# A change to a kernel

A Trainium2 kernel in raw Bass. Each change is traced through the code before it is run; then its result is given, and at the end why.

## The inputs

From the reference program:

~~~python
D_MODEL = 2048
BATCH = 1
SEQ = 512
DEPTH = 1
HEAD_DIM = D_MODEL // 16
N_HEADS_MOBA = 6
N_HEADS_FOX = 6
N_HEADS_MEM = 4
W_MOBA = N_HEADS_MOBA * HEAD_DIM
W_FOX = N_HEADS_FOX * HEAD_DIM
W_MEM = N_HEADS_MEM * HEAD_DIM
MIX_WIDTH = W_MOBA + W_FOX + W_MEM
IN_WIDTH = 4 * W_MOBA + 4 * W_FOX + N_HEADS_FOX + 2 * W_MEM
N_MEM = 256
MOBA_BLOCK = 256
MOBA_TOPK = 3
MOBA_Q_CHUNK = 16
FOX_Q_BLOCK = 128
T5_BUCKETS = 32
T5_MAX_DIST = 128
EPS = 1e-6
NEG = -1e30
kernel_name = "hybrid_moba_fox_memory_parallel_heads"
_drawn_inputs = setup_inputs
def setup_inputs(seed: int = 0) -> dict:
    key = jax.random.key(seed)
    ks = jax.random.split(key, 11)
    f32 = jnp.float32
    x = jax.random.normal(ks[0], (BATCH, SEQ, D_MODEL), f32)
    mem = jax.random.normal(ks[1], (BATCH, N_MEM, D_MODEL), f32)
    w_in = jax.random.normal(ks[2], (DEPTH, D_MODEL, IN_WIDTH), f32) * D_MODEL ** -0.5
    b_forget = 2.0 + 0.5 * jax.random.normal(ks[3], (DEPTH, N_HEADS_FOX), f32)
    w_mem_kv = jax.random.normal(ks[4], (DEPTH, D_MODEL, 2 * W_MEM), f32) * D_MODEL ** -0.5
    w_out = jax.random.normal(ks[5], (DEPTH, MIX_WIDTH, D_MODEL), f32) * MIX_WIDTH ** -0.5
    g_pre = 1.0 + 0.1 * jax.random.normal(ks[6], (DEPTH, D_MODEL), f32)
    g_post = 1.0 + 0.1 * jax.random.normal(ks[7], (DEPTH, D_MODEL), f32)
    g_mem = 1.0 + 0.1 * jax.random.normal(ks[8], (DEPTH, D_MODEL), f32)
    rel_bias = 0.5 * jax.random.normal(ks[9], (N_HEADS_MOBA, T5_BUCKETS), f32)
    return {"x": x, "mem": mem, "w_in": w_in, "b_forget": b_forget, "w_mem_kv": w_mem_kv,
            "w_out": w_out, "g_pre": g_pre, "g_post": g_post, "g_mem": g_mem,
            "rel_bias": rel_bias}
def setup_inputs(seed=0):
    import zlib
    import numpy as np
    out = dict(_drawn_inputs(seed))
    spreads = {}
    factors = {'g_mem': 2.897}
    for name, (base, spread) in spreads.items():
        noise = np.random.default_rng([zlib.crc32(name.encode()), seed]).standard_normal(out[name].shape)
        drawn = base * np.exp(spread * noise) if base else spread * noise
        out[name] = jnp.asarray(drawn.astype(out[name].dtype))
    for name, factor in factors.items():
        out[name] = (out[name] * factor).astype(out[name].dtype)
    return out
~~~

## The kernel

This version passes the check below. Parts that the changes do not touch are left out, as marked.

~~~python
import math
from contextlib import ExitStack
import numpy as np
import concourse.bass as bass
from concourse import mybir
F32 = mybir.dt.float32
F32R = mybir.dt.float32r
BF16 = mybir.dt.bfloat16
ALU = mybir.AluOpType
ACTF = mybir.ActivationFunctionType
AX_X = mybir.AxisListType.X
P = 128
D = 2048
S = 512
T2 = S // 2
KT = D // P
KH = KT // 2
QB = S // P
NMEM = 256
MB = NMEM // P
DH = 128
NA, NB, NM = 6, 6, 4
# ... lines 23 to 30 left out
TABLE = 640
# ... lines 32 to 38 left out
STRIPS_MEM = 2 * NM
# ... lines 40 to 46 left out
SUBS = KH // 2
TILES = MB + QB
LAST_TILE = NAB - 1 - KH
TOK_A, TOK_B, TOK_C, TOK_D, TOK_E, TOK_F, TOK_G = range(7)
R11, R21, R22, R12 = range(4)
WHOLE = {TOK_A: 0, TOK_D: 1, TOK_F: 2}
# ... lines 53 to 59 stand in the diff
LOAD_DURING = {1: 2, 2: 3, 3: 4, 4: 5}
SQUARE_DURING = {0: 2, 1: 3, 2: 4, 3: 5}
SCALE_DURING = {1: 2, 2: 3, 3: 4, 4: 5}
TURN_DURING = {3: (1, 0), 4: (1, 1), 5: (2, 0), 6: (2, 1)}
TURNS = 8 * TILES // 2
# ... lines 65 to 123 left out
def build(nc, x, mem, w_in, b_forget, w_mem_kv, w_out, g_pre, g_post, g_mem, rel_bias, buckets, out):
    ctx = ExitStack()
    with ctx:
        base = [(nc.sbuf_base + 31) // 32 * 32]
        def place(name, shape, dt, at=None):
            off = base[0] if at is None else at
            t = nc.alloc_sbuf_tensor_at(name, shape, dt, offset=off)
            if at is None:
                base[0] = off + (4 * int(np.prod(shape[1:])) + 31) // 32 * 32
            return t, off
        tok, tok_at = place("tok", [P, 3, 2, KH, T2], F32R)
# ... lines 135 to 141 left out
        ybuf, _ = place("ybuf", [P, S], F32)
        prob, prob_at = place("prob", [P, 2, S], F32)
        pT, pT_at = place("pT", [P, 2, QB, S], F32R)
# ... lines 145 to 147 left out
        vT, vT_at = place("vT", [P, S], F32)
        _, spare_at = place("spare", [P, T2], F32)
        one_six, _ = place("one_six", [P, T2], F32)
        five, _ = place("five", [P, T2], F32)
        last_two, _ = place("last_two", [P, T2], F32)
        ident, _ = place("ident", [P, P], F32)
        mask, _ = place("mask", [P, P], F32)
        eps, _ = place("eps", [P, 1], F32)
        gains, _ = place("gains", [P, 2, KT], F32)
        gains_neg, _ = place("gains_neg", [P, KT], F32)
        relT, _ = place("relT", [BUCKETS + 1, NA], F32)
        bfor, _ = place("bfor", [NB, 1], F32)
        wf_raw, _ = place("wf_raw", [P, KT, NB], F32)
        wf_sum, _ = place("wf_sum", [P, KH, NB], F32)
        sq, _ = place("sq", [P, 8], F32)
        part, _ = place("part", [P, QB, OCH], F32)
        stat, _ = place("stat", [P, 6, 8], F32)
        negmax, _ = place("negmax", [P, QB], F32)
        rowmax, _ = place("rowmax", [P, QB], F32)
        rowsum, _ = place("rowsum", [P, QB], F32)
        rinv, _ = place("rinv", [P, QB], F32)
        stage, _ = place("stage", [P, 4, D], F32, at=ws_at)
        memT, _ = place("memT", [P, 2, KT, NMEM], F32R, at=tok_hi_at)
        tok_f32, _ = place("tok_f32", [P, 4, KH, T2], F32, at=tok_lo_at)
        pT_mem, _ = place("pT_mem", [P, 2, MB, S], F32R, at=pT_at)
        kmv, kmv_at = place("kmv", [P, 4 * NM, NMEM], F32R, at=pT_at + 4 * 2 * MB * S)
        waste, _ = place("waste", [P, D], BF16, at=kmv_at + 4 * 8 * NMEM)
        waste_mem, _ = place("waste_mem", [P, D], BF16, at=kmv_at + 4 * 12 * NMEM)
        rstd_mem, _ = place("rstd_mem", [P, NMEM], F32, at=sm_at)
        rstd_diag, _ = place("rstd_diag", [P, MB, P], F32, at=sm_at + 4 * NMEM)
        k_mem, _ = place("k_mem", [P, NMEM], F32, at=bias_low_at)
        gain_rows, _ = place("gain_rows", [KT, 2, P], F32, at=bias_low_at + 4 * NMEM)
        ones, _ = place("ones", [P, P], F32, at=bias_low_at + 4 * 2 * NMEM)
        wf, _ = place("wf", [P, 4, KH, 38], F32R, at=vT_at + 4 * NMEM)
        hot, _ = place("hot", [BUCKETS + 1, TABLE], F32, at=tok_at + 4 * 2 * 2 * KH * T2)
        table, _ = place("table", [NA, TABLE], F32, at=prob_at)
        fbuf, _ = place("fbuf", [NB, 4, S], F32, at=sm_at)
        whole_f32, _ = place("whole_f32", [P, 3, 2, KH, T2], F32, at=tok_at)
        first_w = [sums[:, 2], sums[:, 1], sums[:, 0], place("first_w3", [P, PW], F32, at=q_at)[0][:]]
        other_w = [raw[:, 4], raw[:, 5], place("other_w2", [P, PW], F32, at=kv_at)[0][:],
                   place("other_w3", [P, PW], F32, at=sm_at)[0][:]]
        extra, _ = place("extra", [P, 2, PW], F32R, at=raw_at + 4 * 4 * PW)
        out_five, _ = place("out_five", [P, 2, S], F32, at=kv_at + 4 * 2 * S)
        out_six, _ = place("out_six", [P, 2, S], F32, at=vT_at)
        waste_o, _ = place("waste_o", [P, S], BF16, at=sm_at + 4 * PW)
        gpost, _ = place("gpost", [P, D], F32, at=gate_at)
# ... lines 194 to 200 left out
        def token_f32(i):
            return tok_f32[:, LATE[i]] if i in LATE else whole_f32[:, WHOLE[i], 1]
# ... lines 203 to 212 left out
        table_banks = [(c_ps, 0, S), (e_ps, S, TABLE)]
        f_ps = pt_ps[0]
# ... lines 215 to 250 left out
        used = sem("used")
# ... lines 252 to 256 left out
        bank_turned = sem("bank_turned")
        bank_hi = sem("bank_hi")
        bank_taken = sem("bank_taken")
        late_f32 = sem("late_f32")
        late_hi = sem("late_hi")
        late_ready = sem("late_ready")
# ... lines 263 to 270 left out
        table_made = sem("table_made")
        table_copied = sem("table_copied")
        wf_cleared = sem("wf_cleared")
        wf_hi = sem("wf_hi")
        wf_ready = sem("wf_ready")
        f_done = sem("f_done")
        f_low = sem("f_low")
        f_z = sem("f_z")
# ... lines 279 to 287 left out
        six_taken = sem("six_taken")
# ... lines 289 to 370 left out
        def product_done(engine, g, i, b):
            if b == 0:
                engine.wait_ge(half_done, OUT_PRODUCTS.index((g, i)) + 1)
# ... lines 374 to 382 left out
        def _(sp):
            def load_tile(t):
                if t == 4:
                    sp.wait_ge(bank_turned, 8)
# ... lines 387 to 407 left out
            for t in range(STRIPS_MEM):
# ... lines 409 to 414 left out
                if t == 2:
# ... lines 416 to 420 left out
                    sp.dma_start(wf_raw[:], w_in_v[:, :, COL_F:COL_F + NB]).then_inc(forget_landed, 16)
# ... lines 422 to 433 left out
            for p in range(PAIRS):
# ... lines 435 to 438 left out
                if p == NM + 1:
                    sp.wait_ge(f_scan, 1)
                    sp.dma_start(negc_dram, fbuf[:, 1, :]).then_inc(negc_stored, 16)
# ... lines 442 to 447 left out
                if p == 0:
                    sp.wait_ge(table_copied, 2)
                    sp.dma_start(table_dram, table[:]).then_inc(table_stored, 16)
# ... lines 451 to 458 left out
            def load_first(g, j):
# ... lines 460 to 465 left out
                elif j == 2:
                    sp.wait_ge(lo_done, operand(last_pair, TOK_F) + 1)
# ... lines 468 to 470 left out
            def load_other(g, j):
                if g > 0:
                    sp.wait_ge(lo_done, out_operand((g - 1, TOK_F, j)) + 1)
# ... lines 474 to 536 left out
            sp.wait_ge(used, product_end(1, TOK_B))
# ... lines 538 to 541 left out
            sp.wait_ge(used, product_end(1, TOK_C))
# ... lines 543 to 552 left out
        def _(pe):
# ... lines 554 to 559 left out
            def strip(t, between):
                if t >= 2:
                    pe.wait_ge(mem_free, t - 1)
                for half in range(2):
                    pe.wait_ge(lo_done, 2 * t + half + 1)
# ... lines 565 to 570 stand in the diff
                    if half == 0:
                        between()
            def product(p, i):
                bank = {TOK_B: e_ps, TOK_F: e_ps, TOK_D: c_ps}.get(i, d_ps[p % 2])
                if i == TOK_A and p >= 2:
                    second_taken(pe, p - 2)
                if i == TOK_B and p == 0:
                    pe.wait_ge(v_ready, NM)
                if i == TOK_B and p >= 1:
# ... lines 580 to 588 left out
                if p == 0 and i in LATE:
                    pe.wait_ge(late_ready, LATE_ORDER.index(i) + 1)
# ... lines 591 to 597 left out
            def turn_tiles(pair, half):
                for b in range(4 * half, 4 * half + 4):
                    n = 8 * pair + b
                    if b % 4 == 0:
                        for i in range(2):
                            if pair == 0:
                                pe.wait_ge(mem_landed[i][half], 16)
                            else:
                                pe.wait_ge(tile_scaled, 2 * (pair - 1) + i + 1)
                    if pair == 0 and b == 7:
                        pe.wait_ge(bank_taken, 1)
                    if n >= 12:
                        pe.wait_ge(bank_taken, n - 3)
                    for j in range(2):
                        kt = 2 * b + j
# ... lines 613 to 615 left out
                    last.then_inc(bank_turned, 1)
# ... lines 617 to 653 left out
            def turn_probs(head, g):
                if head.memory:
                    blocks = [(qb, kb) for kb in range(MB) for qb in (2 * g, 2 * g + 1)]
                    if head.m == 0:
                        pe.wait_ge(f_z, 1)
# ... lines 659 to 670 left out
            def prob_times_v(head):
                pe.wait_ge(pt_ready, head.pt + (2 if head.memory else 3))
                pe.wait_ge(v_ready, head.v + 1)
                bank = pt_ps[0]
# ... lines 675 to 687 left out
            def make_tables():
                pe.wait_ge(mask_row_ready, 1)
                pe.wait_ge(rel_landed, 32)
                for bank, lo_, hi_ in table_banks:
                    pe.matmul(bank[0:NA, 0:hi_ - lo_], relT[:], hot[:, lo_:hi_], start=True, stop=True
                              ).then_inc(table_made, 1)
# ... lines 694 to 703 left out
            turn_tiles(0, 0)
            turn_tiles(0, 1)
            def spread_rstd():
# ... lines 707 to 720 stand in the diff
                    make_tables()
                if t == NM + 1:
# ... lines 723 to 729 stand in the diff
                for k in range(KH):
                    for h in range(2):
                        last = pe.matmul(f_ps[0:38, cols], wf[:, which, k], halves[h][:, k], start=first and k + h == 0,
                                         stop=final and k == KH - 1 and h == 1, skip_group_check=True)
                return last
# ... lines 735 to 745 stand in the diff
                    return
                if head.memory:
                    if i == 0:
# ... lines 749 to 766 left out
                        turn_probs(head, 2)
                    if i == 4:
                        prob_times_v(head)
# ... lines 770 to 775 stand in the diff
                hi, lo = token_operand(i)
                cols = slice(P * b, P * (b + 1))
                for e in range(2):
                    k = 2 * j + e
                    last = three(bank[b][:], (hi[:, k, cols], lo[:, k, cols]), (w[:, 0, e], w[:, 1, e]),
                                 i in (TOK_A, TOK_B) and k == 0, k == KH - 1)
                return last
            def before_block(g, i, b):
# ... lines 784 to 793 left out
                if i == TOK_B and g == 1:
                    pe.wait_ge(o_gained, result_count(0, TOK_F, b))
# ... lines 796 to 803 left out
            for n, (g, i, j) in enumerate(STEPS):
                bank = {TOK_D: out_c, TOK_B: out_e, TOK_F: out_e}.get(i, out_d[g])
# ... lines 806 to 846 left out
        def _(act):
            def hi(n, dst, src):
                act.activation(dst, src, ACTF.Copy).then_inc(hi_done, 1)
# ... lines 850 to 865 left out
            def hi_out(step):
# ... lines 867 to 876 left out
                if step == STEPS[-1]:
                    act.wait_ge(lo_done, out_operand((g, TOK_F, 1)) + 1)
# ... lines 879 to 891 left out
            def hi_memory(b0, b1):
                for b in range(b0, b1):
                    act.wait_ge(bank_turned, b + 1)
                    for j in range(2):
                        kt = 2 * b + j
                        last = act.activation(memT[:, 0, kt], turn_ps(0, b)[:, T2 * j:T2 * (j + 1)],
                                              ACTF.Copy, scale=gains[:, 0, kt:kt + 1])
                    last.then_inc(bank_hi, 1)
            def take_tokens(pair, half):
                for b in range(4 * half, 4 * half + 4):
                    act.wait_ge(bank_turned, 8 * pair + b + 1)
                    for j in range(2):
                        kt = 2 * b + j
                        k = kt % KH
                        src = turn_ps(pair, b)[:, T2 * j:T2 * (j + 1)]
                        g, g_neg = gains[:, 1, kt:kt + 1], gains_neg[:, kt:kt + 1]
                        if (pair, half) == (1, 0):
                            act.activation(tok[:, WHOLE[TOK_A], 0, k], src, ACTF.Copy, scale=g_neg)
                            last = act.activation(token_f32(TOK_B)[:, k], src, ACTF.Copy, scale=g)
                        elif (pair, half) == (1, 1):
                            act.activation(tok[:, WHOLE[TOK_D], 0, k], src, ACTF.Copy, scale=g)
                            last = act.activation(token_f32(TOK_G)[:, k], src, ACTF.Copy, scale=g)
# ... lines 914 to 927 stand in the diff
                if i in (TOK_A, TOK_B, TOK_C):
                    act.wait_ge(used, operand(p, i) + 1)
                if i == TOK_A:
                    if p > 0:
                        first_taken(act, p - 1, 0)
                    act.activation(c_ps[:, 0:T2], d, ACTF.Copy, scale=-1.0).then_inc(c_seeded, 1)
                if i == TOK_B:
                    if p > 0:
                        act.wait_ge(last_two_ready, p)
                    act.activation(five[:], e_ps[:, 0:T2], ACTF.Copy, scale=-1.0).then_inc(five_taken, 1)
                if i == TOK_C:
                    if p > 0:
                        act.wait_ge(e_less_six, p)
                    act.activation(one_six[:], d, ACTF.Copy).then_inc(six_taken, 1)
            def first_strip(p, i):
                half, bank = (0, c_ps) if i == TOK_D else (1, e_ps)
                cols = slice(T2 * half, T2 * (half + 1))
                act.wait_ge(used, operand(p, i) + 1)
                if p >= NM and (p - NM) % 2:
# ... lines 947 to 949 left out
                    act.activation(vT[:, cols], bank[:, 0:T2], ACTF.Copy).then_inc(v_copied, 1)
# ... lines 951 to 954 left out
                act.activation(q[:, 0, cols], bank[:, 0:T2], ACTF.Copy, scale=SCALE).then_inc(q_hi, 1)
            def second_strip(p, i):
# ... lines 957 to 964 left out
                if p >= NM and (p - NM) % 2 == 0:
                    if late:
                        act.wait_ge(scores_done, ABHead((p - NM) // 2).scores)
                    act.activation(kv[:, cols], src, ACTF.Copy).then_inc(k_hi, 1)
# ... lines 969 to 972 left out
                act.activation(gate[:, cols], src, ACTF.Tanh, scale=0.5).then_inc(gate_tanh, 1)
            def hi_v(count, dst, src):
                act.wait_ge(v_turned, count + 1)
                act.activation(dst, src, ACTF.Copy).then_inc(v_hi, 1)
# ... lines 977 to 994 left out
            def normalise(head, pair):
                act.wait_ge(rinv_ready, 2 * head.hh + pair + 1)
                for qb in (2 * pair, 2 * pair + 1):
# ... lines 998 to 1001 left out
                    act.activation(part_, part_, ACTF.Copy, scale=rinv[:, qb:qb + 1]).then_inc(prob_ready, 1)
# ... lines 1003 to 1021 left out
            for t in range(STRIPS_MEM):
                def hi_next(half):
                    if t + 1 < STRIPS_MEM:
                        hi_mem(2 * (t + 1) + half)
                    else:
                        hi_operand(0, half)
                hi_next(0)
                if 1 <= t <= NM:
# ... lines 1030 to 1035 stand in the diff
                    squares(0)
                    act.wait_ge(mem_squared, 1)
                    root(1, 0, MB)
# ... lines 1039 to 1047 left out
                if t == 5:
                    act.wait_ge(forget_landed, 32)
                    act.wait_ge(wf_cleared, 2)
                    act.activation(wf[:, 0, :, 0:NB], wf_raw[:, 0:KH], ACTF.Copy, scale=-1.0)
# ... lines 1052 to 1066 stand in the diff
                    first_strip(p, i)
                if i == TOK_G and p >= NM:
                    second_strip(p, TOK_G)
# ... lines 1070 to 1076 stand in the diff
                if head is not None and head.memory:
                    if i == 1:
                        exps(head, 0)
# ... lines 1080 to 1114 left out
            for p in range(PAIRS):
                for i in range(PRODUCTS):
# ... lines 1117 to 1122 left out
                    if p == last_pair and i == TOK_E:
                        act.wait_ge(y_landed[TOK_A], 16)
                        hi_y(TOK_A)
                    after_operand(p, i)
            def square(g, i, b):
# ... lines 1128 to 1140 left out
                act.activation(waste_o[:], src, ACTF.Square, accum_out=part[:, s, n:n + 1]).then_inc(part_done, 1)
            def out_taken(g, i):
                if i == TOK_A:
# ... lines 1144 to 1147 left out
                    for b in range(2):
                        product_done(act, g, i, b)
                        act.activation(out_c[b][:], out_d[g][b][:], ACTF.Copy, scale=-1.0).then_inc(out_seeded, 1)
                if i == TOK_B:
# ... lines 1152 to 1155 left out
                    for b in range(2):
                        product_done(act, g, i, b)
                        act.activation(out_five[:, b], out_e[b][:], ACTF.Copy, scale=-1.0).then_inc(out_five_taken, 1)
                if i == TOK_C:
                    if g > 0:
                        act.wait_ge(out_less_six, 2 * g)
                    for b in range(2):
                        product_done(act, g, i, b)
                        act.activation(out_six[:, b], out_d[g][b][:], ACTF.Copy).then_inc(out_six_taken, 1)
# ... lines 1165 to 1208 left out
        def _(dve):
# ... lines 1210 to 1214 left out
            def minus(dst, a_, hi_):
                return dve.tensor_tensor(dst, a_, hi_.bitcast(F32), ALU.subtract)
            def lo_mem(n):
                dve.wait_ge(hi_done, n + 1)
                minus(ring[:, n % RING, 1], raw_tile(n), ring[:, n % RING, 0]).then_inc(lo_done, 1)
            def add_weights(p, i):
                if i not in SUM_OF:
                    return
                s = SUM_OF[i]
                for j in {0: (R21, R22), 1: (R11,), 2: (R11, R21), 3: (R12,)}[s]:
                    m = piece(p, j)
                    dve.wait_ge(raw_landed[m % RAW], 16 * (m // RAW + 1))
                before = 4 * p + s - SUMS
                if before >= 0:
                    dve.wait_ge(lo_done, operand(before // 4, SUM_USER[before % 4]) + 1)
                if s == 1:
                    dve.wait_ge(sum_done, 4 * p + 1)
                elif s == 3:
                    dve.wait_ge(sum_done, 4 * p + 2)
                elif s == 0 and p > 0:
                    dve.wait_ge(sum_done, 4 * p)
                one, two = {0: (raw_tile(piece(p, R21)), raw_tile(piece(p, R22))),
                            1: (sum_tile(p, 0), raw_tile(piece(p, R11))),
                            2: (raw_tile(piece(p, R11)), raw_tile(piece(p, R21))),
                            3: (sum_tile(p, 1), raw_tile(piece(p, R12)))}[s]
                dve.tensor_tensor(sum_tile(p, s), one, two, ALU.add).then_inc(sum_done, 1)
            def lo_operand(p, i):
                n = operand(p, i)
                dve.wait_ge(hi_done, n + 1)
                src = sum_tile(p, SUM_OF[i]) if i in SUM_OF else raw_tile(piece(p, PIECE_OF[i]))
                minus(ring[:, n % RING, 1], src, ring[:, n % RING, 0]).then_inc(lo_done, 1)
            def add_out(step):
# ... lines 1247 to 1249 left out
                if i == TOK_C:
                    dve.wait_ge(lo_done, out_operand((g, TOK_B, j)) + 1)
                    other = first_w[j]
                else:
# ... lines 1254 to 1257 left out
                    else:
                        dve.wait_ge(sum_done, out_sum_count((g, TOK_C, j)))
                        dve.wait_ge(lo_done, out_operand((g, TOK_C if i == TOK_F else TOK_A, j)) + 1)
                sum_ = out_weights(step)
                dve.tensor_tensor(sum_, sum_, other, ALU.add).then_inc(sum_done, 1)
            def lo_out(step):
                dve.wait_ge(hi_done, out_operand(step) + 1)
                slot = out_slot(step)
                minus(slot[:, 1], out_weights(step), slot[:, 0]).then_inc(lo_done, 1)
            def rstd(count, col, meanwhile=lambda: None, n=1):
# ... lines 1268 to 1278 left out
                chain(dve.tensor_scalar(stat[:, 3, c], stat[:, 3, c], -0.5, 1.5, ALU.mult, ALU.add))
                chain(dve.tensor_tensor(stat[:, 4, c], stat[:, 2, c], stat[:, 3, c], ALU.mult))
            def scale_tile(t):
                dve.wait_ge(squares_done, t)
# ... lines 1283 to 1290 stand in the diff
                        last = dve.scalar_tensor_tensor(
                            out=memT[:, 1, kt], in0=turn_ps(0, b)[:, T2 * j:T2 * (j + 1)],
                            scalar=gains[:, 0, kt:kt + 1], in1=memT[:, 0, kt].bitcast(F32),
# ... lines 1294 to 1299 stand in the diff
                        kt = 2 * b + j
                        k = kt % KH
                        src = turn_ps(pair, b)[:, T2 * j:T2 * (j + 1)]
# ... lines 1303 to 1316 stand in the diff
                minus(tok_lo[:, LATE[i]], token_f32(i), tok_hi[:, LATE[i]]).then_inc(late_ready, 1)
            def gated(head):
# ... lines 1319 to 1322 left out
                bank = pt_ps[0]
                dve.scalar_tensor_tensor(out=ybuf[:], in0=bank[:], scalar=0.5, in1=gate[:], op0=ALU.mult,
                                         op1=ALU.mult).then_inc(y_raw, 1)
            def take_product(p, i):
                if i == TOK_C:
                    dve.wait_ge(six_taken, p + 1)
                    dve.wait_ge(five_taken, p + 1)
                    dve.tensor_tensor(e_ps[:, 0:T2], e_ps[:, 0:T2], one_six[:], ALU.subtract).then_inc(e_less_six, 1)
                if i == TOK_E:
                    dve.wait_ge(used, operand(p, i) + 1)
                    dve.tensor_tensor(last_two[:], d_ps[p % 2][:, 0:T2], five[:], ALU.add).then_inc(last_two_ready, 1)
            def first_strip(p, i):
# ... lines 1335 to 1337 left out
                half, bank = (0, c_ps) if i == TOK_D else (1, e_ps)
                cols = slice(T2 * half, T2 * (half + 1))
                dve.wait_ge(q_hi, 2 * head.hh + half + 1)
                dve.scalar_tensor_tensor(out=q[:, 1, cols], in0=bank[:, 0:T2], scalar=SCALE, in1=q[:, 0, cols].bitcast(F32),
                                         op0=ALU.mult, op1=ALU.subtract).then_inc(q_ready, 1)
            def second_strip(p, i):
# ... lines 1344 to 1347 left out
                if p >= NM and (p - NM) % 2 == 0:
# ... lines 1349 to 1351 left out
                    minus(kv[:, low_cols], src, kv[:, cols]).then_inc(k_ready, 1)
# ... lines 1353 to 1358 left out
            def copy_v_mem(t):
# ... lines 1360 to 1362 left out
                dve.tensor_tensor(vT[:, 0:NMEM], d_ps[t % 2][:, 0:NMEM], rstd_mem[:], ALU.mult).then_inc(mem_free, 1)
            def lo_v(count, lo_, src, hi_):
                dve.wait_ge(v_hi, count + 1)
                minus(lo_, src, hi_).then_inc(v_ready, 1)
            def lo_v_mem(m):
                lo_v(m, kmv[:, 2 * NM + 2 * m + 1], v_mem_ps[m % 2][:, 0:NMEM], kmv[:, 2 * NM + 2 * m])
            def row_max(head, i):
# ... lines 1370 to 1378 left out
                if i == 0 and head.forgetting:
                    dve.wait_ge(bias_masked, MASK_PARTS * (head.a - NA + 1))
# ... lines 1381 to 1389 left out
            def invert(head, pair):
                dve.wait_ge(exp_done, head.scores + (pair + 1 if head.memory else 2 * pair + 2))
                two = slice(2 * pair, 2 * pair + 2)
                dve.reciprocal(rinv[:, two], rowsum[:, two]).then_inc(rinv_ready, 1)
            def lo_pt(head, g):
                dve.wait_ge(pt_hi, head.pt + g + 1)
                for src, kbs, qs in turned(g, head.memory):
                    last = minus(turned_p(head.memory)[:, 1, kbs, qs], turned_bank(g, head.memory)[:, src].rearrange(
                        "p (k t) -> p k t", k=kbs.stop - kbs.start), turned_p(head.memory)[:, 0, kbs, qs])
                last.then_inc(pt_ready, 1)
# ... lines 1400 to 1412 stand in the diff
                if 1 <= t <= NM:
                    dve.wait_ge(used, 2 * t)
                    if t > 1:
                        dve.wait_ge(k_taken, t - 1)
                    dve.tensor_tensor(k_mem[:], d_ps[(t - 1) % 2][:, 0:NMEM], rstd_mem[:], ALU.mult
# ... lines 1418 to 1420 left out
                if 1 <= t <= NM:
                    dve.wait_ge(k_hi, t)
# ... lines 1423 to 1438 stand in the diff
                    for half in range(2):
                        dve.wait_ge(mem_landed[1][half], 16)
                    dve.tensor_tensor_reduce(waste_mem[:], stage[:, 1], stage[:, 1], 1.0, 0.0, ALU.mult, ALU.add,
# ... lines 1442 to 1446 left out
                        dve.tensor_scalar(rstd_diag[:, i], ident[:], stat[:, 4, i:i + 1], None, ALU.mult
                                          ).then_inc(diag_ready, 1)
# ... lines 1449 to 1455 stand in the diff
                    dve.wait_ge(wf_hi, 1)
                    dve.wait_ge(wf_cleared, 2)
                    dve.scalar_tensor_tensor(out=wf[:, 0, :, 32:32 + NB], in0=wf_raw[:, 0:KH], scalar=-1.0,
                                             in1=wf[:, 0, :, 0:NB].bitcast(F32), op0=ALU.mult, op1=ALU.subtract)
                    minus(wf[:, 1, :, 32:32 + NB], wf_raw[:, KH:KT], wf[:, 1, :, 0:NB])
# ... lines 1461 to 1478 stand in the diff
                    take_product(p, i)
                if head is not None and not head.memory and p == head.pair_g:
# ... lines 1481 to 1484 left out
            def after_operand(p, i):
                if i == TOK_C:
                    take_product(p, i)
                if i in (TOK_D, TOK_F):
# ... lines 1489 to 1494 stand in the diff
                if p == NM - 1 and i == TOK_G:
                    dve.wait_ge(f_parts, 1)
                    dve.tensor_tensor_scan(fbuf[:, 1], fbuf[:, 3], fbuf[:, 0], 0.0, ALU.add, ALU.add).then_inc(f_scan, 1)
# ... lines 1498 to 1510 left out
                elif head is not None and p == head.pair_g:
# ... lines 1512 to 1514 left out
                    if i == 4:
                        row_max(head, 2)
                        row_max(head, 3)
                        if p == last_pair:
                            lo_y(TOK_A, 1).then_inc(y_ready, 1)
# ... lines 1520 to 1540 left out
            def add_y(i, one, two, op):
                dve.tensor_tensor(token_f32(i), token_f32(one), token_f32(two), op).then_inc(y_sum, 1)
# ... lines 1543 to 1550 left out
            def y_work(n):
                if n == 0:
                    lo_v(last_head.v, kv[:, 3 * S:4 * S], pt_ps[1][:], kv[:, 2 * S:3 * S])
                    lo_y(TOK_D, 3, 0, LAST_TILE)
                    lo_y(TOK_D, 3, LAST_TILE + 1, KH).then_inc(y_ready, 1)
# ... lines 1556 to 1560 left out
                if n == 6:
                    dve.wait_ge(y_landed[TOK_B], 16)
                    dve.wait_ge(y_landed[TOK_E], 16)
                    add_y(TOK_B, TOK_B, TOK_E, ALU.subtract)
                if n == 8:
                    dve.wait_ge(y_landed[TOK_F], 32)
# ... lines 1567 to 1569 left out
                if n == 9:
                    dve.wait_ge(y_sum, 2)
                    lo_y(TOK_B, 5).then_inc(y_ready, 1)
# ... lines 1573 to 1575 left out
                if n == 11:
                    dve.wait_ge(y_sum, 3)
                    lo_y(TOK_C, 6).then_inc(y_ready, 1)
# ... lines 1579 to 1584 left out
                if n == 19:
                    lo_y(TOK_F, 9).then_inc(y_ready, 1)
# ... lines 1587 to 1618 left out
            def finish(m, s, meanwhile):
                dve.wait_ge(part_done, max(n for n, r in enumerate(results) if r[2] == s) + 1)
                dve.tensor_reduce(sq[:, s:s + 1], part[:, s], AX_X, ALU.add).then_inc(ssq_done, 1)
# ... lines 1622 to 1624 left out
                for j in range(OCH):
                    o = result_tile(s, j)
                    dve.wait_ge(o_gained, [r[2:] for r in results].index((s, j)) + 1)
                    dve.scalar_tensor_tensor(out=o, in0=o, scalar=stat[:, 4, s:s + 1], in1=xres[s][:, S * j:S * (j + 1)],
                                             op0=ALU.mult, op1=ALU.add).then_inc(final_done, 1)
# ... lines 1630 to 1649 left out
        def _(pool):
# ... lines 1651 to 1659 left out
                               pattern=[[-1, P]], channel_multiplier=1).then_inc(pool_consts, 1)
            steps = [2]
            def chain(ins):
# ... lines 1663 to 1668 stand in the diff
            pool.tensor_tensor(s2, s2, z, ALU.subtract).then_inc(f_neg, 1)
            chain(pool.tensor_scalar(z, z, 0.0, None, ALU.min))
            pool.wait_ge(f_exp, 1)
            pool.tensor_scalar(p, e, 2.0, None, ALU.add).then_inc(f_den, 1)
# ... lines 1673 to 1681 left out
            pool.tensor_tensor(z, p, z, ALU.subtract).then_inc(f_parts, 1)
            for a in range(NA, NAB):
                pool.wait_ge(bias_landed, 16 * (a + 1))
                pool.tensor_tensor(bias[:, S - P:S], bias[:, S - P:S], mask[:], ALU.add).then_inc(bias_masked, 1)
# ... lines 1686 to 1692 left out
            def add_piece(g, i, j):
# ... lines 1694 to 1696 left out
                elif i == TOK_E:
                    pool.wait_ge(sum_done, out_sum_count((g, TOK_C, j)))
                else:
                    pool.wait_ge(lo_done, out_operand((g, TOK_C, j)) + 1)
                pool.dma_start(as_rows(tile[j]), w_out_piece(g, *OUT_PART[i], j), accum_op=ALU.add).then_inc(added[j], 16)
# ... lines 1702 to 1720 left out
~~~

## The check

Each version is built for the chip and then run in the instruction-level simulator with its race detector on. The run must end, and the outputs must be finite and agree with the reference within bounds. A version can fail by a data race, a semaphore race, a deadlock, NaN or inf, wrong values, a read of memory that it has not written, or a refusal by the build. The simulator fills memory that was never written with NaN and refuses most reads of bytes that still belong to an earlier tile. The race detector takes semaphore waits and drains, with what follows from them, as order. Queue order serves between TensorE's matmuls and transposes, except in the row-tile case below; on another engine it does not order a compute instruction's write after an earlier compute instruction's read, whatever the distance. It also counts as data races, when nothing orders them, two engines on one PSUM bank and 32-partition quadrant, reads included; two matmuls from different row tiles of one tiling mode into one bank and quadrant; and two Pool instructions in which different Q7 cores both read or both write the same 16 partitions, the cores being counted from each operand's start partition. A wait on an engine's compute instruction covers its earlier compute instructions. Most reads of SBUF or PSUM bytes last written under another tensor's name are refused, padding included.

## Change 1, to the kernel above

~~~diff
--- before.py
+++ after.py
@@ -53,7 +53,7 @@
 LATE = {TOK_B: 0, TOK_C: 1, TOK_E: 2, TOK_G: 3}
 Y_PART = {TOK_A: (0, 0), TOK_B: (0, 0), TOK_D: (1, 0), TOK_E: (0, 1), TOK_F: (1, 1), TOK_G: (1, 0)}
 Y_ORDER = [TOK_A, TOK_D, TOK_B, TOK_C, TOK_E, TOK_G, TOK_F]
-LATE_ORDER = [TOK_E, TOK_B, TOK_C, TOK_G]
+LATE_ORDER = [TOK_B, TOK_C, TOK_E, TOK_G]
 PIECE_OF = {TOK_A: R11, TOK_D: R12, TOK_G: R22}
 SUM_OF = {TOK_B: 0, TOK_C: 1, TOK_E: 2, TOK_F: 3}
 SUM_USER = [TOK_B, TOK_C, TOK_E, TOK_F]
@@ -565,6 +565,8 @@
                     w = weights(2 * t + half)
                     for k in range(KH):
                         kt = KH * half + k
+                        if t == 0 and k % 2 == 0:
+                            pe.wait_ge(bank_taken, kt // 2 + 1)
                         last = three(d_ps[t % 2][:, 0:NMEM], (w[:, 0, k], w[:, 1, k]), (memT[:, 0, kt], memT[:, 1, kt]),
                                      kt == 0, kt == KT - 1)
                     last.then_inc(used, 1)
@@ -707,14 +709,11 @@
                 pe.wait_ge(diag_ready, MB)
                 pe.matmul(c_ps[:, 0:NMEM], ones[:], rstd_diag[:], start=True, stop=True).then_inc(rstd_spread, 1)
             def between(t):
-                if t == 0:
-                    pe.wait_ge(bank_taken, 8)
                 if t == 1:
                     spread_rstd()
                 if t in TURN_DURING:
                     turn_tiles(*TURN_DURING[t])
             pe.wait_ge(gain_copied, 1)
-            pe.wait_ge(bank_taken, 4)
             for t in range(STRIPS_MEM):
                 strip(t, lambda: between(t))
                 if t == 3:
@@ -723,7 +722,7 @@
                     pe.wait_ge(table_copied, 2)
                 if t > NM:
                     turn_v_mem(t - 1 - NM)
-            pe.wait_ge(bank_taken, TURNS)
+            pe.wait_ge(bank_hi, TURNS)
             pe.wait_ge(wf_ready, 1)
             def forget_gates(which, i, cols, first=False, final=False):
                 halves = token_operand(i)
@@ -735,11 +734,10 @@
             forget_gates(0, TOK_A, slice(0, T2), first=True)
             forget_gates(1, TOK_D, slice(0, T2))
             turn_v_mem(NM - 1)
+            pe.wait_ge(bank_taken, TURNS)
             forget_gates(3, TOK_F, slice(T2, S))
             pe.wait_ge(v_ready, NM - 1)
             pe.matmul(c_ps[:, 0:T2], tok[:, 0, 0, 0, 0:P], tok[:, 0, 0, 0], start=True, stop=True)
-            pe.wait_ge(late_ready, 1)
-            forget_gates(2, TOK_E, slice(T2, S), final=True).then_inc(f_done, 1)
             def attention(p, i):
                 head = head_before(p)
                 if head is None:
@@ -770,6 +768,9 @@
             for p in range(PAIRS):
                 for i in range(PRODUCTS):
                     product(p, i)
+                    if p == 0 and i == TOK_D:
+                        pe.wait_ge(late_ready, LATE_ORDER.index(TOK_E) + 1)
+                        forget_gates(2, TOK_E, slice(T2, S), final=True).then_inc(f_done, 1)
                     attention(p, i)
             def out_passes(g, i, j, b, bank):
                 w = out_slot((g, i, j)).rearrange("p h (e n) -> p h e n", e=2)
@@ -914,14 +915,15 @@
                         elif (pair, half) == (2, 0):
                             last = act.activation(token_f32(TOK_E)[:, k], src, ACTF.Copy, scale=g)
                         else:
-                            last = act.activation(tok[:, WHOLE[TOK_F], 0, k], src, ACTF.Copy, scale=g)
+                            act.activation(tok[:, WHOLE[TOK_F], 0, k], src, ACTF.Copy, scale=g)
+                            last = act.activation(token_f32(TOK_C)[:, k], src, ACTF.Copy, scale=g)
                     last.then_inc(bank_hi, 1)
             def hi_late(i):
-                if i == LATE_ORDER[0]:
+                if i == TOK_B:
                     act.wait_ge(used, MEM_PIECES)
                     act.wait_ge(bank_taken, TURNS)
-                if i == TOK_G:
-                    act.wait_ge(late_f32, 1)
+                else:
+                    act.wait_ge(late_f32, [TOK_E, TOK_C, TOK_G].index(i) + 1)
                 act.activation(tok_hi[:, LATE[i]], token_f32(i), ACTF.Copy).then_inc(late_hi, 1)
             def take_product(p, i):
                 d = d_ps[p % 2][:, 0:T2]
@@ -1030,6 +1032,10 @@
                     act.wait_ge(mem_free, t)
                     act.activation(kmv[:, 2 * (t - 1)], k_mem[:], ACTF.Copy).then_inc(k_hi, 1)
                 hi_next(1)
+                if t == NM + 1:
+                    for i, (bank, lo_, hi_) in enumerate(table_banks):
+                        act.wait_ge(table_made, i + 1)
+                        act.activation(table[:, lo_:hi_], bank[0:NA, 0:hi_ - lo_], ACTF.Copy).then_inc(table_copied, 1)
                 if t == 0:
                     for half in range(2):
                         act.wait_ge(mem_landed[0][half], 16)
@@ -1052,15 +1058,13 @@
                     act.activation(wf[:, 1, :, 0:NB], wf_raw[:, KH:KT], ACTF.Copy)
                     act.activation(wf[:, 2, :, 0:NB], wf_raw[:, 0:KH], ACTF.Copy)
                     act.activation(wf[:, 3, :, 0:NB], wf_sum[:], ACTF.Copy).then_inc(wf_hi, 1)
-            hi_late(TOK_E)
             hi_v_mem(2)
+            hi_late(TOK_B)
             hi_operand(0, 2)
-            hi_late(TOK_B)
             hi_v_mem(3)
             hi_late(TOK_C)
+            hi_late(TOK_E)
             hi_late(TOK_G)
-            act.wait_ge(f_done, 1)
-            act.activation(fbuf[:, 1], f_ps[32:32 + NB, :], ACTF.Copy).then_inc(f_low, 1)
             def before_operand(p, i):
                 take_product(p, i)
                 if i in (TOK_D, TOK_F):
@@ -1070,7 +1074,10 @@
             def after_operand(p, i):
                 if i == TOK_E and p >= NM:
                     second_strip(p, TOK_E)
-                if p == 0 and i == TOK_D:
+                if p == 0 and i == TOK_E:
+                    act.wait_ge(f_done, 1)
+                    act.activation(fbuf[:, 1], f_ps[32:32 + NB, :], ACTF.Copy).then_inc(f_low, 1)
+                if p == 0 and i == TOK_G:
                     act.wait_ge(f_neg, 1)
                     act.activation(fbuf[:, 1], fbuf[:, 2], ACTF.Exp).then_inc(f_exp, 1)
                 head = head_before(p)
@@ -1283,8 +1290,8 @@
                 rstd(t, t)
                 one = stage[:, t % 4]
                 dve.tensor_scalar(one, one, stat[:, 4, t:t + 1], None, ALU.mult).then_inc(tile_scaled, 1)
-            def lo_memory(half):
-                for b in range(4 * half, 4 * half + 4):
+            def lo_memory(b0, b1):
+                for b in range(b0, b1):
                     dve.wait_ge(bank_hi, b + 1)
                     for j in range(2):
                         kt = 2 * b + j
@@ -1294,6 +1301,12 @@
                             op0=ALU.mult, op1=ALU.subtract)
                     last.then_inc(bank_taken, 1)
             def take_tokens(pair, half):
+                if (pair, half) == (2, 1):
+                    dve.wait_ge(bank_hi, TURNS)
+                    dve.tensor_tensor(token_f32(TOK_E), token_f32(TOK_E), token_f32(TOK_C), ALU.subtract
+                                      ).then_inc(late_f32, 1)
+                    minus(tok[:, WHOLE[TOK_F], 1], token_f32(TOK_C), tok[:, WHOLE[TOK_F], 0]).then_inc(bank_taken, 4)
+                    return
                 for b in range(4 * half, 4 * half + 4):
                     dve.wait_ge(bank_hi, 8 * pair + b + 1)
                     for j in range(2):
@@ -1303,14 +1316,11 @@
                         g, g_neg = gains[:, 1, kt:kt + 1], gains_neg[:, kt:kt + 1]
                         def scaled(dst, by, other, op):
                             return dve.scalar_tensor_tensor(out=dst, in0=src, scalar=by, in1=other, op0=ALU.mult, op1=op)
-                        if (pair, half) != (2, 0):
-                            i, by = {(1, 0): (TOK_A, g_neg), (1, 1): (TOK_D, g), (2, 1): (TOK_F, g)}[(pair, half)]
+                        if pair == 1:
+                            i, by = {(1, 0): (TOK_A, g_neg), (1, 1): (TOK_D, g)}[(pair, half)]
                             last = scaled(tok[:, WHOLE[i], 1, k], by, tok[:, WHOLE[i], 0, k].bitcast(F32), ALU.subtract)
                         if (pair, half) == (2, 0):
                             last = scaled(token_f32(TOK_B)[:, k], g_neg, token_f32(TOK_B)[:, k], ALU.add)
-                        if (pair, half) == (2, 1):
-                            scaled(token_f32(TOK_C)[:, k], g, token_f32(TOK_B)[:, k], ALU.add)
-                            last = scaled(token_f32(TOK_E)[:, k], g_neg, token_f32(TOK_E)[:, k], ALU.add)
                     last.then_inc(bank_taken, 1)
             def lo_late(i):
                 dve.wait_ge(late_hi, LATE_ORDER.index(i) + 1)
@@ -1400,13 +1410,22 @@
             dve.memset(relT[BUCKETS:BUCKETS + 1, :], 1.0).then_inc(mask_row_ready, 1)
             dve.wait_ge(gain_turned, 2)
             dve.tensor_copy(gains[:].rearrange("p g k -> p (g k)"), d_ps[0][:, 0:2 * KT]).then_inc(gain_copied, 1)
-            lo_memory(0)
+            lo_memory(0, 2)
             lo_mem(0)
+            lo_memory(2, 4)
             lo_mem(1)
-            lo_memory(1)
+            lo_memory(4, 8)
             dve.wait_ge(gain_copied, 1)
             dve.tensor_scalar(gains_neg[:], gains[:, 1], -1.0, None, ALU.mult).then_inc(gain_negated, 1)
+            def lo_next(t, half):
+                if t + 1 < STRIPS_MEM:
+                    lo_mem(2 * (t + 1) + half)
+                else:
+                    add_weights(0, half + 1)
+                    lo_operand(0, half)
             for t in range(STRIPS_MEM):
+                if t > 0:
+                    lo_next(t, 0)
                 if t == 1:
                     dve.wait_ge(rstd_spread, 1)
                     chain(dve.tensor_copy(rstd_mem[:], c_ps[:, 0:NMEM]))
@@ -1423,16 +1442,9 @@
                     minus(kmv[:, 2 * (t - 1) + 1], k_mem[:], kmv[:, 2 * (t - 1)]).then_inc(k_taken, 1)
                 if t > NM:
                     copy_v_mem(t - 1)
-                for half in range(2):
-                    if t + 1 < STRIPS_MEM:
-                        lo_mem(2 * (t + 1) + half)
-                    else:
-                        add_weights(0, half + 1)
-                        lo_operand(0, half)
-                if t == NM + 1:
-                    for i, (bank, lo_, hi_) in enumerate(table_banks):
-                        dve.wait_ge(table_made, i + 1)
-                        dve.tensor_copy(table[:, lo_:hi_], bank[0:NA, 0:hi_ - lo_]).then_inc(table_copied, 1)
+                if t == 0:
+                    lo_next(t, 0)
+                lo_next(t, 1)
                 if t >= 6:
                     lo_v_mem(t - 6)
                 if t == 0:
@@ -1449,7 +1461,6 @@
                 if t in TURN_DURING:
                     take_tokens(*TURN_DURING[t])
                 if t == 4:
-                    dve.memset(wf[:].bitcast(F32), 0.0).then_inc(wf_cleared, 1)
                     dve.wait_ge(forget_landed, 32)
                     dve.tensor_tensor(wf_sum[:], wf_raw[:, 0:KH], wf_raw[:, KH:KT], ALU.add).then_inc(wf_cleared, 1)
                 if t == 5:
@@ -1461,18 +1472,17 @@
                     minus(wf[:, 2, :, 32:32 + NB], wf_raw[:, 0:KH], wf[:, 2, :, 0:NB])
                     minus(wf[:, 3, :, 32:32 + NB], wf_sum[:], wf[:, 3, :, 0:NB]).then_inc(wf_ready, 1)
             copy_v_mem(STRIPS_MEM - 1)
+            lo_v_mem(2)
             dve.wait_ge(bank_taken, TURNS)
-            dve.tensor_tensor(token_f32(TOK_G), token_f32(TOK_G), token_f32(TOK_C), ALU.subtract).then_inc(late_f32, 1)
-            lo_late(TOK_E)
-            lo_v_mem(2)
-            lo_operand(0, 2)
+            dve.tensor_tensor(token_f32(TOK_C), token_f32(TOK_C), token_f32(TOK_B), ALU.add).then_inc(late_f32, 1)
             lo_late(TOK_B)
             lo_v_mem(3)
+            lo_operand(0, 2)
+            dve.wait_ge(late_f32, 2)
+            dve.tensor_tensor(token_f32(TOK_G), token_f32(TOK_G), token_f32(TOK_C), ALU.subtract).then_inc(late_f32, 1)
             lo_late(TOK_C)
+            lo_late(TOK_E)
             lo_late(TOK_G)
-            dve.wait_ge(f_low, 1)
-            dve.scalar_tensor_tensor(out=fbuf[:, 0], in0=f_ps[0:NB, :], scalar=bfor[:, 0:1], in1=fbuf[:, 1],
-                                     op0=ALU.add, op1=ALU.add).then_inc(f_z, 1)
             def before_operand(p, i):
                 head = head_before(p)
                 if i == TOK_E:
@@ -1489,6 +1499,10 @@
                     first_strip(p, i)
                 if p >= NM and i in (TOK_E, TOK_G):
                     second_strip(p, i)
+                if p == 0 and i == TOK_E:
+                    dve.wait_ge(f_low, 1)
+                    dve.scalar_tensor_tensor(out=fbuf[:, 0], in0=f_ps[0:NB, :], scalar=bfor[:, 0:1], in1=fbuf[:, 1],
+                                             op0=ALU.add, op1=ALU.add).then_inc(f_z, 1)
                 if p == 1 and i == TOK_G:
                     dve.wait_ge(f_den, 1)
                     dve.reciprocal(fbuf[:, 3], fbuf[:, 3]).then_inc(f_rec, 1)
@@ -1663,6 +1677,8 @@
                 steps[0] += 1
                 ins.then_inc(f_pool, 1)
                 pool.wait_ge(f_pool, steps[0])
+            pool.wait_ge(table_made, 2)
+            pool.memset(wf[:].bitcast(F32), 0.0).then_inc(wf_cleared, 1)
             z, e, s2, p = fbuf[:, 0], fbuf[:, 1], fbuf[:, 2], fbuf[:, 3]
             pool.wait_ge(f_z, 1)
             chain(pool.tensor_scalar(s2, z, 0.0, 2.0, ALU.min, ALU.mult))
~~~

### Trace

1. The hunks in order.
- `LATE_ORDER` becomes B, C, E, G (semaphores `late_hi`, `late_ready`).
- PE `strip`: strip 0 waits on `bank_taken` chunk by chunk. The waits for 8 and 4 go.
- PE: `bank_taken` TURNS becomes `bank_hi` TURNS. The `bank_taken` wait moves ahead of `forget_gates(3, TOK_F)`.
- PE: `forget_gates(2, TOK_E)` moves into pair 0 after product D (`f_ps`, `f_done`).
- ACT `take_tokens`: (2,1) also writes `token_f32(TOK_C)`. `hi_late` gets waits on `late_f32` 1, 2, 3.
- ACT takes over the table copy. Its late order changes. `f_low` moves to pair 0 operand E and `f_exp` to operand G.
- DVE: `lo_memory(b0, b1)` is split. (2,1) becomes two SBUF instructions. `lo_next` is reordered. The table copy and the `wf` memset go. The late tail is reordered. `f_z` moves to pair 0 operand E.
- Pool: a memset of `wf` after `table_made` 2, incrementing `wf_cleared`.

2. Can `product` wait for the wrong late token? ACT issues `hi_late` B, C, E, G and DVE `lo_late` B, C, E, G. Counts 1 to 4 match `LATE_ORDER.index(i) + 1`. Closed.

3. Strip 0. At `kt` 0 the wait is `bank_taken` 1, at 6 it is 4, at 8 it is 5, and at 14 it is 8. Chunk b covers `kt` 2b and 2b+1, so each pair is covered, and every later strip has the 8 behind it. DVE runs chunks 0-1, `lo_mem(0)`, 2-3, `lo_mem(1)`, 4-7, and needs nothing from strip 0 for them. Tile 7 waits for `bank_taken` 1, which comes before `lo_mem(0)`. Does starting earlier meet a tile bank? Strip 0 writes `d_ps[0]`, which also held the gains that DVE copies before `lo_memory`. `turn_ps` is left out. The printed reuse (only tile 7 waits, on tile 0) fits seven banks beside that one, and `gain_copied` guards the gains.

4. Turn banks. For (2,1), n = 20 to 23 waits for `bank_taken` 17 to 20, all from DVE in (2,0), so the single increment of 4 starves nobody: 20 + 4 = 24 = `TURNS`. DVE waits for `bank_hi` 24 and then reads SBUF only, so PE's `bank_hi` wait frees the last banks. The earlier ones are covered by the 20 that n = 23 waited for. TOK_A and TOK_D lo parts are counted by 16, and TOK_F by the moved wait for 24. The Trainium skill's overview lists compute semaphores as incrementing by 1. Whether the builder refuses 4 is not visible in these lines; it stays a small doubt.

5. Table copy on ACT at t = 5. PE makes the tables after strip 3 and waits for `table_copied` 2 only after strip 5. ACT has `hi_mem(13)` before it, whose ring wait, unless the ring has one slot, needs at most `used` 12, given by strip 5. No cycle is seen. ACT reads PSUM and writes fp32 SBUF, which is legal.

6. `wf` on Pool. It occupies 4·8·38·4 = 4864 bytes from the upper half of `vT`, through `spare`, `one_six`, `five` and into `last_two` (5120 available). `copy_v_mem` writes only `vT[:, 0:NMEM]`. `wf_cleared` now has one Pool and one DVE increment, but every wait is for 2, the total, so neither can stand in for the other. ACT and DVE wait for 2 before touching `wf`. Pool writes SBUF only. Closed.

7. Values. Old: C = g·src + B, E = E − g·src, G = G − C. New: ACT puts g·src in C, DVE does E −= C, F lo = C − F hi, C += B, G −= C. The algebra is the same. Between F lo (a read of C) and `C += B` (a write of C) stands `dve.wait_ge(bank_taken, TURNS)`, which the F-lo instruction itself meets. The earlier read by E −= C is covered too.

8. The late tail. `tok_f32` is placed at `tok_lo_at`, and `lo_late` writes `tok_lo[:, LATE[i]]` from `token_f32(i)`. By that placement this is in place, destroying the fp32 token. (The definition of `tok_lo` itself is left out; its name and address give the aliasing.) The printed order of issue keeps the arithmetic: `C += B` comes before `lo_late(TOK_B)`, and `G -= C` before `lo_late(TOK_C)`. Is each read finished before the write?
- `C += B` reads B and increments `late_f32` to 2.
- The next instruction is `lo_late(TOK_B)`. It waits for `late_hi` 1 and writes B's bytes.
- `late_hi` 1 comes from ACT's `hi_late(TOK_B)`, which waits for `used` MEM_PIECES and `bank_taken` TURNS, not for `late_f32`. `hi_v_mem(2)` before it waits on `v_turned`.
- `bank_taken` 24 is met before `C += B` is issued. PE's printed path to the V turns has no wait on `late_f32` 2 either.
So nothing printed makes DVE's write of B follow DVE's read of B. The check does not take Vector queue order for a write after an earlier read.

9. The same for C. `dve.wait_ge(late_f32, 2)` orders the read of new C. Then `G -= C` reads C and raises `late_f32` to 3, and `lo_late(TOK_C)` follows at once with a wait for `late_hi` 2. ACT's `hi_late(TOK_C)` waits for `late_f32` 2, the earlier increment; only `hi_late(TOK_G)` waits for 3. `hi_operand(0, 2)` can at most depend on PE's product A, which no longer follows any `late_ready` wait. This read of C and write of C are also unordered.

10. Could such a pair be accepted on one engine? The code guards its own DVE reads elsewhere: `k_mem` is rewritten only after `dve.wait_ge(k_taken, t - 1)`, which DVE's own reader increments. In the old text `C = g·src + B` came before the `bank_taken` TURNS wait, so the read of B was covered. For C, the old PE waited for `late_ready` 1 before pair 0, and that increment stood behind `G -= C`; a `used` wait in ACT's `hi_operand(0, 2)` could carry that order on, though its body is left out. The diff moves the cover of B away, and PE's wait for `late_ready` 1 too.

11. Remaining moves. PE's wait for `late_ready` 3 after product D needs only DVE and ACT work that precedes their pair-0 loops. `f_done`, `f_low`, `f_z`, `f_neg` and `f_exp` then follow in order at operands E and G. No cycle is seen.

12. Weighing. The write of B by `lo_late(TOK_B)` against the read in `C += B` is unordered on every schedule, and the write of C against `G -= C` likewise. Values would probably still be right, since the queue issues them in order, but the race detector should report the pair for B first. The increment of 4 is a lesser doubt. The forecast is a data race.

Verdict before the run: it fails with a data race (chance of passing: 11 in 100).

### Result

The version failed with a data race.

~~~text
RaceCondition: Single-core race (core 0)
READ(wf_96) without proper synchronization with prior op WRITE(one_six_65) which is Activation instruction #127, but this READ is only synchronized with Activation instructions through #124.
Prior Instruction I-8073 : ACT Activation wait:S[used]>=19 out=[dt.float32@one_six_65_set:[[256, 128], [1, 256]]] in=[dt.float32@d_ps0_set:[[512, 128], [1, 256]], 0, 1, 0] func=ActivationFunctionType.Copy  update:S[six_taken]++1
Current Instruction I-1371 :  PE Matmult wait:S[late_ready]>=3 out=[dt.float32@pt_ps0_set+256:[[512, 38], [1, 256]]] in=[dt.float32r@tok_hi_51_set+4096:[[8192, 128], [1, 256]], dt.float32r@wf_96_set+608:[[1216, 128], [1, 38]]] start_tensor_calc=False stop_tensor_calc=False tile_size=(128, 64) tile_position=(0, 0) 
~~~

## Trying a fix

The PE reads `wf` from element 608 = 2·8·38, so it reads `wf[:, 2]`, bytes 2432 to 3648 from upper `vT`. `one_six` lies at 2048 to 3072 and `five` at 3072 to 4096. ACT fills `five` at product B and `one_six` at product C (`used` 19), whereas the change reads those weights only after product D: the weights are gone, beyond a missing wait. The gate must precede product B, whose `used` 18 then guards both writes. After product A, `used` 17 stays available to `hi_operand(0, 2)`, which may need it; waiting before A could deadlock. Step 8 and step 9 name two in-place late writes lacking order after DVE reads; waits for `late_f32` 2 and 3 supply it.

~~~diff
--- before.py
+++ after.py
@@ -769,5 +769,5 @@
                 for i in range(PRODUCTS):
                     product(p, i)
-                    if p == 0 and i == TOK_D:
+                    if p == 0 and i == TOK_A:
                         pe.wait_ge(late_ready, LATE_ORDER.index(TOK_E) + 1)
                         forget_gates(2, TOK_E, slice(T2, S), final=True).then_inc(f_done, 1)
@@ -1476,9 +1476,10 @@
             dve.wait_ge(bank_taken, TURNS)
             dve.tensor_tensor(token_f32(TOK_C), token_f32(TOK_C), token_f32(TOK_B), ALU.add).then_inc(late_f32, 1)
+            dve.wait_ge(late_f32, 2)
             lo_late(TOK_B)
             lo_v_mem(3)
             lo_operand(0, 2)
-            dve.wait_ge(late_f32, 2)
             dve.tensor_tensor(token_f32(TOK_G), token_f32(TOK_G), token_f32(TOK_C), ALU.subtract).then_inc(late_f32, 1)
+            dve.wait_ge(late_f32, 3)
             lo_late(TOK_C)
             lo_late(TOK_E)
~~~

The last `wf` read now precedes product B on PE, so ACT's waits for `used` 18 and 19 cover it. The late tail needs at most product A if the ring has two slots, so the wait for `late_ready` 3 closes no cycle. DVE's waits count its own earlier increments, 1 + 1 + 1, and cannot starve. The main doubt is a further fault in left-out lines that the first race hid. Chance of passing: 80 in 100.

The patched version passed the check.

The run confirms that reading `wf[:, 2]` before product B cures the reported fault; it was not run on a chip. The gate still sits in pair 0, but PE now waits for `late_ready` 3 before product B, so overlap with products B to D is given up. The two `late_f32` waits were not tested alone: the first try's "two in-place late writes" guesses at the left-out `tok_lo`, and the ring's slots are left out too.

## Why change 1 failed

The detector takes waits as order, and the rule comes from its message: the read lacks synchronization with Activation's write. Before the change, PE issued `forget_gates(2, TOK_E, ...)` ahead of the pair loop, so Activation's waits for `used` in pair 0 covered it. A chip would be harmed (not run): the gates could take product data for weights, and the Trainium skill's architecture page calls unsynchronized access to the same memory a real hazard.

The trace in hindsight. A wrong cause reached the right outcome. Step 6 listed `one_six` and `five` under `wf`, then "Closed" after checking only the clear, the waits on it and `copy_v_mem`; pair 0's copies into them were not set against the moved read. Step 11, "follow in order", missed it too.

Step 12: "the race detector should report the pair for B first" is false; it reported PE's read of `wf`. That read waits for `late_ready` 3, which counts `lo_late` of B and C, yet neither of those pairs was reported. Step 9's "also unordered" and step 12's "unordered on every schedule" are therefore not borne out as races. The patched version adds waits for both, so its pass does not show that they were needed. Step 8 rested on the placement of `tok_lo`, which is left out.

The pass settles the doubt about incrementing by 4.

To carry over. When a read moves later in the program, list every tensor placed on the same bytes and check that each write that must come after the read is still ordered after it.
